# A change to a kernel

A Trainium2 kernel in raw Bass. Each change is traced through the code before it is run; then its result is given, and at the end why.

## The inputs

From the reference program:

~~~python
D_MODEL = 1024
BATCH = 1
SEQ = 1024
DEPTH = 2
DEC_BATCH = 8
DEC_SEQ = 4
PAST_LEN = 256
PAGE_SIZE = 128
N_A_LAYERS = DEPTH // 2
N_B_LAYERS = DEPTH - N_A_LAYERS
SGU_CHUNK = 128
SGU_GROUPS = 8
SGU_GROUP_DIM = D_MODEL // SGU_GROUPS
N_HEADS = 16
HEAD_DIM = D_MODEL // N_HEADS
SB_BLOCK = 128
SB_BIAS_INIT = -8.0
D_FF = ((8 * D_MODEL // 3 + 255) // 256) * 256
NORM_EPS = 1e-6
kernel_name = 'yoco_sgu_stickbreaking_decode_step'
_drawn_inputs = setup_inputs
def setup_inputs(seed: int = 0) -> dict:
    key = jax.random.key(seed)
    ks = jax.random.split(key, 24)
    n_pages = PAST_LEN // PAGE_SIZE
    n_used = DEC_BATCH * n_pages
    n_phys = (n_used * 5) // 4
    def w(k, shape, fan_in):
        return jax.random.normal(k, shape, jnp.float32) * (fan_in ** -0.5)
    def gain(k, shape):
        return 1.0 + 0.02 * jax.random.normal(k, shape, jnp.float32)
    perm = jax.random.permutation(ks[4], n_phys)[:n_used]
    page_table = perm.reshape(DEC_BATCH, n_pages).astype(jnp.int32)
    return {
        'x_prompt': jax.random.normal(ks[0], (BATCH, SEQ, D_MODEL), jnp.float32),
        'x_sample': jax.random.normal(ks[1], (DEC_BATCH, DEC_SEQ, D_MODEL), jnp.float32),
        'cache_k': jax.random.normal(ks[2], (n_phys, PAGE_SIZE, N_HEADS, HEAD_DIM), jnp.float32),
        'cache_v': jax.random.normal(ks[3], (n_phys, PAGE_SIZE, N_HEADS, HEAD_DIM), jnp.float32),
        'page_table': page_table,
        'norm_mix_g': gain(ks[5], (DEPTH, D_MODEL)),
        'a_w_in': w(ks[6], (N_A_LAYERS, D_MODEL, 2 * D_MODEL), D_MODEL),
        'a_v_g': gain(ks[7], (N_A_LAYERS, D_MODEL)),
        'a_ws': w(ks[8], (N_A_LAYERS, SGU_GROUPS, SGU_CHUNK, SGU_CHUNK), SGU_CHUNK),
        'a_bs': 1.0 + 0.02 * jax.random.normal(ks[9], (N_A_LAYERS, SGU_GROUPS, SGU_CHUNK), jnp.float32),
        'a_w_out': w(ks[10], (N_A_LAYERS, D_MODEL, D_MODEL), D_MODEL),
        'kv_norm_g': gain(ks[11], (D_MODEL,)),
        'w_k': w(ks[12], (D_MODEL, D_MODEL), D_MODEL),
        'w_v': w(ks[13], (D_MODEL, D_MODEL), D_MODEL),
        'b_w_q': w(ks[14], (N_B_LAYERS, D_MODEL, D_MODEL), D_MODEL),
        'b_sb_bias': SB_BIAS_INIT + 0.1 * jax.random.normal(ks[21], (N_B_LAYERS, N_HEADS), jnp.float32),
        'b_w_o': w(ks[15], (N_B_LAYERS, D_MODEL, D_MODEL), D_MODEL),
        'norm_ffn_g': gain(ks[16], (DEPTH, D_MODEL)),
        'w_gate': w(ks[17], (DEPTH, D_MODEL, D_FF), D_MODEL),
        'w_up': w(ks[18], (DEPTH, D_MODEL, D_FF), D_MODEL),
        'w_down': w(ks[19], (DEPTH, D_FF, D_MODEL), D_FF),
        'norm_final_g': gain(ks[20], (D_MODEL,)),
    }
def setup_inputs(seed=0):
    import zlib
    import numpy as np
    out = dict(_drawn_inputs(seed))
    spreads = {}
    factors = {'cache_k': 6.479,
     'cache_v': 5.131,
     'a_v_g': 8.328,
     'a_bs': 4.701,
     'kv_norm_g': 7.724,
     'b_w_q': 4.004,
     'b_sb_bias': 8.0,
     'norm_ffn_g': 3.193,
     'norm_final_g': 8.565}
    for name, (base, spread) in spreads.items():
        noise = np.random.default_rng([zlib.crc32(name.encode()), seed]).standard_normal(out[name].shape)
        drawn = base * np.exp(spread * noise) if base else spread * noise
        out[name] = __import__('jax').numpy.asarray(drawn.astype(out[name].dtype))
    for name, factor in factors.items():
        out[name] = (out[name] * factor).astype(out[name].dtype)
    return out
~~~

## The kernel

This version passes the check below. Parts that the changes do not touch are left out, as marked.

~~~python
from contextlib import ExitStack
import concourse.bass as bass
from concourse import mybir
P = 128
F32 = mybir.dt.float32
F32R = mybir.dt.float32r
BF16 = mybir.dt.bfloat16
I32 = mybir.dt.int32
ALU = mybir.AluOpType
ACT = mybir.ActivationFunctionType
D = 1024
KT = D // P
SEQ = 1024
DB, DL = 8, 4
RS = DB * DL
R = SEQ + RS
RT = SEQ // P
NC = 3
CH = R // NC
HEADS, HD = 16, 64
PAIRS = HEADS // 2
DFF = 2816
FT = DFF // P
FG = FT // 2
PAST, PAGE = 256, 128
PAGES = PAST // PAGE
EPS = 1e-6
TB = 512
# ... lines 29 to 37 stand in the diff
T_KQV = T_FFN[0] + 4 * FG + 8 * FG
T_O = T_KQV + 3
T_FFN[1] = T_O + KT
# ... lines 41 to 51 left out
G_MIX0, G_MIX1, G_V, G_KV, G_FFN0, G_FFN1, G_FINAL = range(7)
# ... lines 53 to 56 left out
def freed_by():
    f = {}
    for n in range(KT):
# ... lines 60 to 68 stand in the diff
        for g in range(FG - 1):
            for n in range(4):
                f[q0 + 4 + 6 * g + n] = t0 + 4 + 12 * g + n + 1
            f[q0 + 8 + 6 * g] = f[q0 + 9 + 6 * g] = t0 + 4 + 12 * g + 12
        f[q0 + 6 * FG - 2] = f[q0 + 6 * FG - 1] = t0 + 12 * FG
    return f
FREED = freed_by()
STEPS = [(b, j, max(0, P * j - TB * b)) for b in (1, 0) for j in range((b + 1) * TB // P - 1, -1, -1)]
NS = len(STEPS)
FIRST = [s for s in range(NS) if s == 0 or STEPS[s - 1][0] != STEPS[s][0]]
# ... lines 79 to 94 left out
O_AT = 4
def aux_at(p, item, more=True):
# ... lines 97 to 100 left out
SC = DB * 2 * DL
def lagging(p, c, s, lag):
    if s >= lag:
        return (p, c, s - lag) if s - lag < NS else None
    return (p - 1, 1 - c, s - lag + NS) if not isinstance(p, int) or p > 0 else None
def yoco_step(nc, x_prompt, x_sample, cache_k, cache_v, page_table, norm_mix_g, a_w_in, a_v_g, a_ws, a_bs, a_w_out,
              kv_norm_g, w_k, w_v, b_w_q, b_sb_bias, b_w_o, norm_ffn_g, w_gate, w_up, w_down, norm_final_g,
              y_prompt, y_sample, k_prompt, v_prompt, k_sample, v_sample, sgu_v):
    ds = bass.ds
    n_phys = cache_k.shape[0]
    with ExitStack() as ctx:
        def sb(name, shape, dt=F32, where=ctx):
            return where.enter_context(nc.sbuf_tensor(name, shape, dt))
        def sem(name):
            return ctx.enter_context(nc.semaphore(name))
# ... lines 116 to 125 left out
        w_raw = sb("w_raw", [P, 2, D])
        w_hi = sb("w_hi", [P, 2, D], F32R)
        w_lo = sb("w_lo", [P, 2, D], F32R)
# ... lines 129 to 135 left out
        gains = sb("gains", [P, 7 * KT])
        ones_col = sb("ones_col", [P, KT])
# ... lines 138 to 144 left out
        with ExitStack() as sgu:
# ... lines 146 to 158 left out
            r_v = sb("r_v", [P, R], where=sgu)
        far = ExitStack()
        in_hi = sb("in_hi", [P, KT, R], F32R, far)
        in_lo = sb("in_lo", [P, KT, R], F32R, far)
# ... lines 163 to 168 stand in the diff
            s_sp = s_a = s_fn
            s_bias = sb("s_bias", [1, DB, 2, DL], where=tail)
            s_mask = sb("s_mask", [RS, DB, 2, DL], where=tail)
            page_ids = sb("page_ids", [1, DB * PAGES], I32, tail)
# ... lines 173 to 180 left out
        with ExitStack() as att:
            sp = sb("sp", [P, 2, 2, TB], where=att)
            sp_part = sb("sp_part", [P, 2, 2, TB], F32R, att)
            a_part = sb("a_part", [P, 2, 2, TB], F32R, att)
            zb = sb("zb", [P, 3, 2, TB], where=att)
# ... lines 186 to 198 left out
        FFN_TILES = (ffn0_tiles, ffn1_tiles)
        with ExitStack() as fin:
            y_t = sb("y_t", [P, KT, R], where=fin)
# ... lines 202 to 207 stand in the diff
        const_in = sem("const_in")
        gain_in = sem("gain_in")
        ws_in_s = sem("ws_in_s")
        x_in_s = [sem(f"x_in_s{i}") for i in range(RT + 1)]
        raw_in = [sem("raw_in0"), sem("raw_in1")]
        pool_const = sem("pool_const")
# ... lines 214 to 219 stand in the diff
        aux_out = sem("aux_out")
        sq_done = sem("sq_done")
        sq_added = sem("sq_added")
# ... lines 223 to 258 left out
        a_done = sem("a_done")
        a_split = sem("a_split")
# ... lines 261 to 266 left out
        chunk_done = sem("chunk_done")
# ... lines 268 to 285 left out
        y_act = sem("y_act")
        y_out = sem("y_out")
        def chunks(ap):
# ... lines 289 to 302 stand in the diff
        ys2 = y_sample.rearrange("b l d -> (b l) d")
        sgu2 = sgu_v[0].rearrange("b l d -> (b l) d")
        ck2, cv2 = (t.rearrange("n s h d -> n s (h d)") for t in (cache_k, cache_v))
        block = ctx.enter_context(nc.Block())
        @block.sync
        def _(sync):
            row = 0
            for g in (norm_mix_g, a_v_g, kv_norm_g, norm_ffn_g, norm_final_g):
                src = g.rearrange("l (k p) -> (l k) p", p=P) if len(g.shape) == 2 else g.rearrange("(k p) -> k p", p=P)
                sync.dma_start(gain_rows[row:row + src.shape[0], :], src).then_inc(gain_in, 16)
# ... lines 313 to 319 left out
            def load(q, src, par):
                if not isinstance(q, int) or q >= 2:
                    sync.wait_ge(w_ready, q - 1)
                dst = w_raw[:, par, :]
                if len(src.shape) == 3:
                    dst = dst.rearrange("p (k m) -> p k m", k=KT)
                sync.dma_start(dst, src).then_inc(raw_in[par], 16)
            load(Q_SGU, col_slab(w_in0, KT), 0)
            load(Q_SGU + 1, col_slab(w_in0, KT + 1), 1)
            sync.dma_start(bs_b[:].rearrange("p g t -> p (g t)"),
                           a_bs.rearrange("o g t -> o (g t)").to_broadcast([P, KT * P])).then_inc(const_in, 16)
            sync.dma_start(head_bias[:], b_sb_bias.to_broadcast([P, HEADS])).then_inc(const_in, 16)
# ... lines 332 to 335 left out
            with sync.Fori(1, KT // 2) as i:
                for c in range(2):
                    load(Q_SGU + 2 * i + c, col_slab(w_in0, KT + 2 * i + c), c)
            with sync.Fori(0, KT // 2) as i:
                for c in range(2):
                    load(Q_SGU + KT + 2 * i + c, col_slab(w_in0, 2 * i + c), c)
# ... lines 342 to 367 stand in the diff
            sync.wait_ge(ids_in, 16)
            def load_page(cache, p, n, dst, landed, used=None, value=None):
                page = sync.value_load(page_ids[0:1, n:n + 1], min_val=0, max_val=n_phys - 1)
                if used is not None:
                    sync.wait_ge(used, value)
                sync.dma_start(dst, cache[ds(page, 1), :, ds(p * P, P)].rearrange("o s n -> (o s) n"))\
                    .then_inc(landed, 16)
            def k_pages(p, rnd, turned=None):
                for n in range(PG * rnd, PG * rnd + PG):
                    load_page(ck2, p, n, k_page[:, n % (2 * PG), :], kp_in[rnd % 2],
                              aux_done if n == PG * rnd and turned is not None else None, turned)
            def v_pages(p, used=None):
                for n in range(DB * PAGES):
                    load_page(cv2, p, n, v_page[:, n, :], vp_in, s_pv if n == 0 and used is not None else None, used)
# ... lines 382 to 393 stand in the diff
                    sync.wait_ge(o_out, 2 * p)
# ... lines 395 to 413 stand in the diff
                if n >= 3:
                    sync.wait_ge(in_ready, 32 + n - 2)
                sync.dma_start(o_back[:, n % 3, :], o_dram[n]).then_inc(o_in[n % 3], 16)
            sync.wait_ge(z_done, NS * PAIRS)
            sync.wait_ge(s_scored, 4 * PAIRS)
            sync.wait_ge(in_ready, 32 + PAIRS - 1)
# ... lines 420 to 429 stand in the diff
            sync.wait_ge(y_out, 16 * (RT + 1))
        @block.gpsimd
        def _(pool):
            gp = nc.gpsimd
# ... lines 434 to 439 left out
            gp.memset(ws_s[:], 0.0).then_inc(pool_const, 1)
# ... lines 441 to 451 left out
            gp.tensor_copy(mask_b[:], scratch[:, 0:P]).then_inc(pool_const, 1)
            for n in range(2):
                pool.wait_ge(aux_out, X_LOAD + 2 + n)
                part = ws_t[:, 4 * n:4 * n + 4, :]
                gp.affine_select(out=part, in_=part, pattern=[[0, 4], [1, P]], compare_op=ALU.is_ge, fill=0.0,
                                 base=0, channel_multiplier=-1).then_inc(ws_masked, 1)
            def split(q, step, i, par, gain, scaled, ring=2, used=tile_done):
# ... lines 459 to 465 stand in the diff
                raw = w_raw[:, par, :].rearrange("p (k m) -> p k m", k=KT)
                hi, lo = (x.rearrange("p (k m) -> p k m", k=KT) for x in slot(q))
                if gain is None:
                    one = ones_col[:].unsqueeze(2).to_broadcast([P, KT, P])
                    gp.tensor_tensor(hi, raw, one, ALU.mult).then_inc(w_hi_done, 1)
                else:
                    g8 = gains[:, KT * gain:KT * gain + KT].unsqueeze(2).to_broadcast([P, KT, P])
                    gp.tensor_tensor(hi, raw, g8, ALU.mult).then_inc(w_hi_done, 1)
                    gp.tensor_tensor(raw, raw, g8, ALU.mult).then_inc(w_scaled, 1)
                    pool.wait_ge(w_scaled, scaled)
                pool.wait_ge(w_hi_done, at + 1)
                gp.tensor_tensor(lo, raw, as32(hi), ALU.subtract).then_inc(w_ready, 1)
            scaled = 0
# ... lines 479 to 485 left out
            with pool.Fori(0, 2) as i:
                for c in range(2):
                    split(Q_SGU + 12 + c, 2, i, c, G_MIX0, scaled + 2 * i + c + 1)
            scaled += 4
            for n in range(2):
                split(Q_WOUT + n, 0, 0, n, None, 0)
# ... lines 492 to 510 stand in the diff
                             fill=MASKED, base=0, channel_multiplier=-1).then_inc(s_mask_done, 1)
# ... lines 512 to 580 stand in the diff
            def bank_free(t):
                if not isinstance(t, int) or t >= 2:
# ... lines 583 to 590 stand in the diff
                        pe.wait_ge(in_ready, first_input + k + 1)
                    ks = slice(k * P, k * P + P)
                    for n, (w, x) in enumerate(((hi, source[0]), (hi, source[1]), (lo, source[0]))):
                        for c in range(NC):
                            last = mm(out[:, c, 0:CH], w[:, ks], x[:, k, c * CH:c * CH + CH],
                                      start=(k == 0 and n == 0), stop=(k == KT - 1 and n == 2))
                last.then_inc(tile_done, 1)
# ... lines 598 to 600 left out
            def row_sums(event):
                pe.wait_ge(sq_added, KT * (event + 1))
# ... lines 603 to 607 left out
            def to_rows(src, x, par):
                for rnd in range(3):
                    aux_free(x + rnd)
                    bank = aux[:, (par + rnd) % 2, :]
                    if rnd < 2:
                        for c in range(4):
                            at = (4 * rnd + c) * P
# ... lines 615 to 627 left out
            for r in range(RT):
                pe.wait_ge(x_in_s[r], 16)
                for n in range(2):
                    x = 3 + 2 * r + n
                    aux_free(x)
                    for c in range(4):
                        at = (4 * n + c) * P
# ... lines 635 to 680 left out
            def projections(t0, q0, first_input, source):
                project(t0, 0, q0, q0, first_input, source)
                project(t0 + 1, 1, q0 + 1, q0 + 1, source=source)
                with pe.Fori(1, KT // 2) as i:
                    for c in range(2):
                        project(t0 + 2 * i + c, c, q0 + 2 * i + c, q0 + c, source=source)
# ... lines 687 to 725 left out
            def scores(p, c, s):
                b, j, c0 = STEPS[s]
# ... lines 728 to 743 left out
            def take_later(p, c, s):
                b, j, c0 = STEPS[s]
                pe.wait_ge(sp_split, NS * p + s + 1)
                first = s in FIRST
# ... lines 748 to 754 left out
            def carry(p, c, s):
                if s not in CARRY:
                    return
                b, j, c0 = STEPS[s]
# ... lines 759 to 764 left out
            def values(p, c, s):
                b, j, c0 = STEPS[s]
# ... lines 767 to 769 left out
                first = s in FIRST
# ... lines 771 to 784 left out
            def sample_scores(p, c, rnd):
                pe.wait_ge(aux_out, aux_at(p, ("p", rnd), not isinstance(p, int) or p < PAIRS - 1) + 1)
                for i in range(PG):
                    b, j = divmod(PG * rnd + i, PAGES)
                    at = j * SC + b * 2 * DL
# ... lines 790 to 796 left out
            def x_turn(p, c, item, more):
                order = X_ORDER if more else [x for x in X_ORDER if x[0] == "p"]
                at = order.index(item)
                kind, r = item
                if at == 0:
                    pe.wait_ge(aux_out, X_ATT + NA * p)
                elif order[at - 1][0] == "c":
                    pe.wait_ge(chunk_out, 9 * p + order[at - 1][1] + 1)
                else:
# ... lines 806 to 814 stand in the diff
                        for m, (w, x) in enumerate(((hi, in_hi), (hi, in_lo), (lo, in_hi))):
                            last = mm(xb[:, 0:CW[chunk]], w[:, ks], x[:, k, cols],
                                      start=(k == 0 and m == 0), stop=(k == KT - 1 and m == 2), skip_group_check=True)
                    last.then_inc(chunk_done, 1)
# ... lines 819 to 823 left out
                else:
                    pe.wait_ge(chunk_out, 9 * p + (0 if kind == "k" else 6) + r + 1)
# ... lines 826 to 847 left out
            def sample_values(p, c, half):
# ... lines 849 to 852 left out
                for n in range(half * DB, half * DB + DB):
                    b, j = divmod(n, PAGES)
                    at = b * 2 * DL
# ... lines 856 to 859 left out
            def pair(p, c, more=True):
                for s in range(NS + (0 if more else 2)):
                    if s < NS:
                        scores(p, c, s)
                    if s in X1 and (more or X1[s][0] == "p"):
                        x_turn(p, c, X1[s], more)
                    if s == S_VALUES[1]:
                        sample_values(p, c, 1)
                    at = lagging(p, c, s, 1)
                    if at is not None:
                        take_later(*at)
                    if s in X2 and (more or X2[s][0] == "p"):
                        x_turn(p, c, X2[s], more)
                    sample(p, c, s)
                    if s == S_VALUES[0]:
                        sample_values(p, c, 0)
                    for lag, work in ((2, values), (1, carry)):
                        at = lagging(p, c, s, lag)
                        if at is not None:
                            work(*at)
            def rows_of_first(x, src, ready):
                pe.wait_ge(tile_out, ready)
                for rnd in range(3):
# ... lines 883 to 889 stand in the diff
                    rows_of_first(X_KV, k_first, T_KQV + 1)
            rows_of_first(X_KV + 3, scratch, T_KQV + 3)
            pe.wait_ge(s_mask_done, 3)
            pair(0, 0)
            with pe.Fori(0, (PAIRS - 2) // 2) as i:
                for c in range(2):
# ... lines 896 to 902 stand in the diff
            pe.wait_ge(sq_added, KT * 6)
            aux_free(X_FINAL)
# ... lines 905 to 909 left out
        def _(act):
            fn = nc.scalar.activation
            def squares(k, src, buf, src_sem, value):
                act.wait_ge(src_sem, value)
                if not isinstance(k, int) or k >= 2:
                    act.wait_ge(sq_added, k - 1)
                fn(buf, src, ACT.Square).then_inc(sq_done, 1)
            def rms(event):
                for c in range(NC):
                    x = X_NORM[event] + c
                    act.wait_ge(aux_done, x + 1)
                    fn(scratch[:, c * CH:c * CH + CH], aux[:, x % 2, 0:CH], ACT.Sqrt, bias=eps[:, 0:1],
                       scale=-1.0 / D).then_inc(aux_out, 1)
# ... lines 923 to 1131 left out
            def pair(p, c, more=True):
                act.wait_ge(bias_done, p + 1)
                for s in range(NS + (0 if more else 2)):
                    for lag, work in ((2, weights), (0, biased), (0, exp_part)):
                        at = lagging(p, c, s, lag) if lag or s < NS else None
                        if at is not None:
                            work(*at)
                        if s == V_SPLIT and work == weights:
                            v_high(p)
                    if more and s - 1 in CHUNK_STEP and CHUNK_STEP[s - 1] < 6:
                        k_high(p, c, CHUNK_STEP[s - 1])
                    if not more and s - O_AT in range(PAIRS - 1):
                        n = s - O_AT
                        act.wait_ge(o_in[n % 3], 16 * (n // 3 + 1))
                        act.wait_ge(chunk_done, 9 * (PAIRS - 1))
                        high(o_back[:, n % 3, :], n)
                    if s in X1 and X1[s][0] == "p":
                        turned(p, c, X1[s], more)
                    if s == S_LOG:
                        act.wait_ge(s_m, p + 1)
                        fn(s_fn[:], s_fn[:], ACT.Exp).then_inc(s_e, 1)
                        act.wait_ge(s_e, p + 1)
                        fn(s_fn[:], s_fn[:], ACT.Ln, bias=1.0).then_inc(s_l, 1)
                    if s == S_EXP:
                        act.wait_ge(s_c, p + 1)
                        fn(s_a[:].rearrange("p j n -> p (j n)"), zs, ACT.Exp).then_inc(s_ad, 1)
                    if s == OUT1:
                        crossed(p, 1)
                    if s == OUT0 and (not isinstance(p, int) or p > 0):
                        crossed(p - 1, 0)
                    if s < NS:
                        log_part(p, c, s)
                    if s in X2 and (more or X2[s][0] == "p"):
                        turned(p, c, X2[s], more)
# ... lines 1166 to 1207 left out
        def _(dve):
# ... lines 1209 to 1331 left out
            def capped(p, c, s):
                b, j, c0 = STEPS[s]
                dve.wait_ge(zb_done, NS * p + s + 1)
                if s >= 2 or not isinstance(p, int) or p > 0:
                    dve.wait_ge(sp_split, NS * p + s - 1)
                vec.tensor_scalar(sp[:, s % 2, :, c0:TB], zb[:, s % 3, :, c0:TB], SP_CAP, None, ALU.min)                    .then_inc(m_done, 1)
            def softplus(p, c, s):
                b, j, c0 = STEPS[s]
                z = sp[:, s % 2, :, c0:TB]
                dve.wait_ge(l_done, NS * p + s + 1)
                vec.tensor_tensor(z, zb[:, s % 3, :, c0:TB], z, ALU.max).then_inc(sp_done, 1)
            def softplus_split(p, c, s):
                b, j, c0 = STEPS[s]
                z = sp[:, s % 2, :, c0:TB]
                hi, lo = (sp_part[:, x, :, c0:TB] for x in range(2))
                if s > 0 and s - 1 in CARRY:
                    dve.wait_ge(carry_done, NCARRY * p + CARRY.index(s - 1) + 1)
                elif s > 0 or not isinstance(p, int) or p > 0:
                    dve.wait_ge(c_done, NS * p + s)
                dve.wait_ge(sp_done, NS * p + s + 1)
# ... lines 1352 to 1357 stand in the diff
                dve.wait_ge(c_done, NS * p + s + 1)
                vec.tensor_tensor(z, ps[:, 2:4, c0:TB], z, ALU.add).then_inc(t_done, 1)
            def chunk_evicted(p, c, r):
                n, chunk = divmod(r, NC)
                w = CW[chunk]
                dst = staged[:, chunk].rearrange("p c m -> p (c m)")[:, 0:w]
# ... lines 1364 to 1370 left out
                dve.wait_ge(chunk_done, 9 * p + r + 1)
                vec.tensor_tensor(dst, aux[:, 0, 0:w], r_row[:, CS[chunk]:CS[chunk] + w], ALU.mult).then_inc(chunk_out, 1)
            def k_low(p, c, r):
                n, chunk = divmod(r, NC)
                src = staged[:, chunk].rearrange("p c m -> p (c m)")
                cols = slice(CS[chunk], CS[chunk] + CP[chunk])
                dve.wait_ge(kq_hi, 6 * (p + 1) + r + 1)
                if chunk == 2:
                    if n == 0:
                        vec.tensor_copy(k_s[:, 1 - c, :], src[:, 2 * P:2 * P + RS]).then_inc(k_s_done, 1)
                    else:
                        vec.tensor_copy(q_s[:], src[:, 2 * P:2 * P + RS])
                vec.tensor_tensor(kq[:, 1 - c, (K_LO, Q_LO)[n], cols], src[:, 0:CP[chunk]],
                                  as32(kq[:, 1 - c, (K_HI, Q_HI)[n], cols]), ALU.subtract).then_inc(kq_ready, 1)
            def v_low(p):
                dve.wait_ge(v_hi_done, p + 1)
                vec.tensor_tensor(v_part[:, :, 1:3, :], v_row[:, 0:RT, :].rearrange("p c (e d) -> p c e d", e=2),
                                  as32(v_part[:, :, 0:4:3, :]), ALU.subtract).then_inc(v_ready, 1)
# ... lines 1389 to 1394 left out
            def sample_out(p):
                dve.wait_ge(s_pv, p + 1)
                for e in range(2):
                    rows = slice(HD * e, HD * e + HD)
                    src = aux[rows, 1, 3 * SC:4 * SC].rearrange("p (b c) -> p b c", b=DB)
# ... lines 1400 to 1402 left out
            def pair(p, c, more=True):
                if not isinstance(p, int) or p > 0:
                    dve.wait_ge(s_scored, 4 * p)
                vec.tensor_copy(pair_bias[:, c, :], head_bias[:, ds(2 * p, 2)]).then_inc(bias_done, 1)
                for e in range(2):
                    rows = slice(HD * e, HD * e + HD)
                    vec.tensor_scalar(q_blk[rows, :, DL * e:DL * e + DL],
                                      q_s[rows, :].rearrange("p (b l) -> p b l", b=DB), HD ** -0.5, None, ALU.mult)\
# ... lines 1411 to 1417 stand in the diff
                        softplus_split(*at)
                    if s == V_SPLIT:
# ... lines 1420 to 1425 stand in the diff
                        out(p, 1)
                    if s == S_CAP:
                        dve.wait_ge(s_scored, 4 * p + 4)
                        vec.tensor_scalar(s_fn[:].rearrange("p j n -> p (j n)"), zs, SP_CAP, None, ALU.min)\
                            .then_inc(s_m, 1)
                    if s == S_SOFT:
                        dve.wait_ge(s_l, p + 1)
                        vec.tensor_tensor(s_sp[:].rearrange("p j n -> p (j n)"), zs,
                                          s_fn[:].rearrange("p j n -> p (j n)"), ALU.max).then_inc(s_spd, 1)
                    if more and s - 2 in CHUNK_STEP and CHUNK_STEP[s - 2] < 6:
                        k_low(p, c, CHUNK_STEP[s - 2])
                    if more and s in CHUNK_STEP:
                        chunk_evicted(p, c, CHUNK_STEP[s])
                    if at is not None:
                        logits(*at)
                    if s == S_VALUES[1]:
                        sample_out(p)
                if not more:
                    out(p, 0)
            def first_low(n, src):
                dve.wait_ge(kq_hi, 3 * n + 3)
                vec.tensor_tensor(kq[:, 0, (K_LO, Q_LO)[n], :], src[:, 0:SEQ], as32(kq[:, 0, (K_HI, Q_HI)[n], :]),
                                  ALU.subtract).then_inc(kq_ready, 3)
# ... lines 1449 to 1492 left out
    for i, shape in enumerate(_OUTS):
# ... lines 1494 to 1497 left out
~~~

## The check

Each version is built for the chip and then run in the instruction-level simulator with its race detector on. The run must end, and the outputs must be finite and agree with the reference within bounds. A version can fail by a data race, a semaphore race, a deadlock, NaN or inf, wrong values, a read of memory that it has not written, or a refusal by the build. The simulator fills memory that was never written with NaN and refuses most reads of bytes that still belong to an earlier tile. The race detector takes semaphore waits and drains, with what follows from them, as order. Queue order serves between TensorE's matmuls and transposes, except in the row-tile case below; on another engine it does not order a compute instruction's write after an earlier compute instruction's read, whatever the distance. It also counts as data races, when nothing orders them, two engines on one PSUM bank and 32-partition quadrant, reads included; two matmuls from different row tiles of one tiling mode into one bank and quadrant; and two Pool instructions in which different Q7 cores both read or both write the same 16 partitions, the cores being counted from each operand's start partition. A wait on an engine's compute instruction covers its earlier compute instructions. Most reads of SBUF or PSUM bytes last written under another tensor's name are refused, padding included.

## Change 1, to the kernel above

~~~diff
--- before.py
+++ after.py
@@ -29,9 +29,18 @@
 SP_CAP = 40.0
 MASKED = -float(2 ** 100)
 Q_SGU, Q_WOUT = 0, 16
-Q_FFN = [24, 24 + 6 * FG + 24 + 8]
-Q_KQV = Q_FFN[0] + 6 * FG
-Q_O = Q_KQV + 3 * PAIRS
+Q_FFN = [24, 24 + 6 * FG]
+Q_END = Q_FFN[1] + 6 * FG
+R_O = 3 * PAIRS
+HALF = D // 2
+JOBS = ([(R_O + n // 2, n % 2) for n in range(12)] + [(n // 2, n % 2) for n in range(2 * R_O)]
+        + [(R_O + n // 2, n % 2) for n in range(12, 2 * KT)])
+NJ = len(JOBS)
+J_KQV = 12
+def kept_at(r):
+    if not isinstance(r, int) or r < R_O:
+        return r + J_KQV // 2
+    return JOBS.index((r, 0)) // 2
 T_SGU = 0
 T_WOUT = T_SGU + 3 * KT
 T_FFN = [T_WOUT + KT, 0]
@@ -60,9 +69,6 @@
         f[Q_SGU + n] = T_SGU + n + 1
         f[Q_SGU + KT + n] = T_SGU + tile_of_gate(n)[0] + 1
         f[Q_WOUT + n] = T_WOUT + n + 1
-        f[Q_O + n] = T_O + n + 1
-    for n in range(3 * PAIRS):
-        f[Q_KQV + n] = T_KQV + n + 1 if n < 3 else NC * (n - 3) + NC
     for q0, t0 in zip(Q_FFN, T_FFN):
         for n in range(4):
             f[q0 + n] = t0 + n + 1
@@ -163,6 +169,10 @@
         with ExitStack() as tail:
             mix_sq = sb("mix_sq", [P, R], where=tail)
         with ExitStack() as tail:
+            pre_raw = sb("pre_raw", [P, HALF], where=tail)
+            pre_hi = sb("pre_hi", [P, HALF], F32R, tail)
+            pre_lo = sb("pre_lo", [P, HALF], F32R, tail)
+        with ExitStack() as tail:
             v_row = sb("v_row", [P, RT + 1, P], where=tail)
             q_blk = sb("q_blk", [P, DB, 2 * DL], where=tail)
             s_fn = sb("s_fn", [P, 3, SC], where=tail)
@@ -202,6 +212,8 @@
             y_row = sb("y_row", [P, RT, D], where=fin)
         h_dram = nc.dram_tensor("h_kept", (KT, P, R), F32, kind="Internal").ap()
         o_dram = nc.dram_tensor("o_kept", (PAIRS - 1, P, R), F32, kind="Internal").ap()
+        kept_hi = nc.dram_tensor("kept_hi", (NJ // 2, P, D), F32R, kind="Internal").ap()
+        kept_lo = nc.dram_tensor("kept_lo", (NJ // 2, P, D), F32R, kind="Internal").ap()
         ys_row = r_row[0:RS, 0:D]
         ps = ctx.enter_context(nc.psum_tensor("ps", [P, 6, TB], F32))
         aux = ctx.enter_context(nc.psum_tensor("aux", [P, 2, TB], F32))
@@ -214,6 +226,12 @@
         w_scaled = sem("w_scaled")
         w_hi_done = sem("w_hi_done")
         w_ready = sem("w_ready")
+        pre_in = sem("pre_in")
+        pre_hi_done = sem("pre_hi_done")
+        pre_scaled = sem("pre_scaled")
+        pre_ready = sem("pre_ready")
+        pre_out = sem("pre_out")
+        slab_in = [sem("slab_in0"), sem("slab_in1")]
         tile_done = sem("tile_done")
         tile_out = sem("tile_out")
         aux_done = sem("aux_done")
@@ -289,14 +307,20 @@
             return ap.rearrange("p (c j) -> p c j", c=NC)
         def slot(q):
             for q0, tiles in zip(Q_FFN, FFN_TILES):
-                if q0 <= q < q0 + 6 * FG and (q - q0) % 4 >= 2 or q == Q_KQV == q0 + 6 * FG:
+                if q0 <= q < q0 + 6 * FG and (q - q0) % 4 >= 2:
                     return tiles[0][:, (q - q0) % 2], tiles[1][:, (q - q0) % 2]
             return w_hi[:, q % 2], w_lo[:, q % 2]
+        def slab_slot(r):
+            if r < 2:
+                return FFN_TILES[0][0][:, r], FFN_TILES[0][1][:, r]
+            return w_hi[:, r % 2], w_lo[:, r % 2]
         def as32(ap):
             return ap.bitcast(F32)
         w_in0, w_out0 = a_w_in[0], a_w_out[0]
         col_slab = lambda w, n: w[:, ds(n * P, P)].rearrange("(k p) m -> p k m", p=P)
         row_slab = lambda w, n: w[ds(n * P, P), :]
+        half_slab = lambda w, n, half: (w[half * HALF:half * HALF + HALF, ds(n * P, P)]
+                                        .rearrange("(k p) m -> p k m", p=P))
         rows_of = lambda ap: ap.rearrange("(c p) m -> p c m", p=P)
         kp2, vp2 = (t[0].rearrange("s h d -> s (h d)") for t in (k_prompt, v_prompt))
         ks2, vs2 = (t.rearrange("b l h d -> (b l) (h d)") for t in (k_sample, v_sample))
@@ -342,26 +366,60 @@
             with sync.Fori(0, KT // 2) as i:
                 for c in range(2):
                     load(Q_WOUT + 2 * i + c, col_slab(w_out0, 2 * i + c), c)
-            def ffn_loads(layer):
-                q0, wg, wu, wd = Q_FFN[layer], w_gate[layer], w_up[layer], w_down[layer]
-                for n in range(4):
-                    load(q0 + n, col_slab(wu if n % 2 else wg, n // 2), n % 2)
-                with sync.Fori(0, FG - 1) as g:
-                    for n in range(4):
-                        load(q0 + 4 + 6 * g + n, col_slab(wu if n % 2 else wg, 2 * g + 2 + n // 2), n % 2)
-                    for n in range(2):
-                        load(q0 + 8 + 6 * g + n, row_slab(wd, 2 * g + n), n)
-                for n in range(2):
-                    load(q0 + 6 * FG - 2 + n, row_slab(wd, FT - 2 + n), n)
-            ffn_loads(0)
+            def ffn_load(layer, n, i=0, par=None):
+                q, wg, wu, wd = Q_FFN[layer] + n + 12 * i, w_gate[layer], w_up[layer], w_down[layer]
+                if n < 4:
+                    load(q, col_slab(wu if n % 2 else wg, n // 2), n % 2)
+                    return
+                g, m = divmod(n - 4, 6)
+                if m < 4 and n < 6 * FG - 2:
+                    load(q, col_slab(wu if m % 2 else wg, 4 * i + 2 * g + 2 + m // 2), n % 2)
+                else:
+                    load(q, row_slab(wd, 4 * i + (2 * g + m - 4 if n < 6 * FG - 2 else n - 6 * FG + FT)), n % 2)
             kqv = (w_k, b_w_q[0], w_v)
-            for n in range(3):
-                load(Q_KQV + n, col_slab(kqv[n], 0), n % 2)
+            def store_part(j, i=0):
+                at, half = j // 2 + 6 * i, j % 2
+                sync.wait_ge(pre_ready, j + 12 * i + 1)
+                for kept, part in ((kept_hi, pre_hi), (kept_lo, pre_lo)):
+                    dst = kept[ds(at, 1)].rearrange("o p d -> (o p) d")
+                    sync.dma_start(dst[:, half * HALF:half * HALF + HALF], part[:]).then_inc(pre_out, 16)
+            def load_part(j, i=0):
+                r, half = JOBS[j]
+                src = half_slab(b_w_o[0], r - R_O, half) if r >= R_O else half_slab(kqv[r % 3], r // 3 + 2 * i, half)
+                sync.dma_start(pre_raw[:].rearrange("p (k m) -> p k m", k=KT // 2), src).then_inc(pre_in, 16)
+            for n in range(16):
+                ffn_load(0, n)
+                if n == 4:
+                    sync.wait_ge(sq_added, 3 * KT)
+                    load_part(0)
+                if n > 4:
+                    store_part(n - 5)
+                    load_part(n - 4)
+            with sync.Fori(0, (FG - 3) // 2) as i:
+                for c in range(12):
+                    ffn_load(0, 16 + c, i)
+                    store_part(J_KQV + c - 1, i)
+                    load_part(J_KQV + c, i)
+            for n in range(2):
+                ffn_load(0, 6 * FG - 2 + n)
+                for m in range(2):
+                    store_part(NJ - 5 + 2 * n + m)
+                    load_part(NJ - 4 + 2 * n + m)
+            store_part(NJ - 1)
+            sync.wait_ge(pre_out, 32 * NJ)
+            def slab(r, slot_r, par, used, value):
+                sync.wait_ge(used, value)
+                for dst, kept in zip(slab_slot(slot_r), (kept_hi, kept_lo)):
+                    sync.dma_start(dst, kept[ds(kept_at(r), 1)].rearrange("o p d -> (o p) d"))\
+                        .then_inc(slab_in[par], 16)
+            for r in range(2):
+                slab(r, r, r, tile_done, FREED[Q_FFN[0] + 6 * FG - 4 + r])
             for n in range(KT):
                 sync.wait_ge(tile_out, T_KQV - KT + n + 1)
                 sync.dma_start(h_dram[n], h[:, n, :]).then_inc(h_kept, 16)
-            for n in range(2):
-                load(Q_KQV + 3 + n, col_slab(kqv[n], 1), (3 + n) % 2)
+            for r in (2, 3):
+                sync.wait_ge(slab_in[r % 2], 32)
+                slab(r, r, r % 2, tile_done, T_KQV)
             sync.wait_ge(tile_done, T_KQV)
             sync.wait_ge(sq_added, 4 * KT)
             sync.dma_start(page_ids[:], page_table.rearrange("(o b) n -> o (b n)", o=1)).then_inc(ids_in, 16)
@@ -382,12 +440,9 @@
             for rnd in range(2):
                 k_pages(0, rnd)
             v_pages(0)
-            def pair(p, c, k_slab=True, more=True):
-                q = Q_KQV + 3 * (p + 1)
-                par = (Q_KQV + 3 * (c + 1)) % 2
-                if more:
-                    load(q + 2, col_slab(w_v, p + 1), par)
-                    load(q + 3, col_slab(w_k, p + 2) if k_slab else col_slab(b_w_o[0], 0), 1 - par)
+            slab(4, 4, 0, tile_done, T_KQV + 3)
+            def pair(p, c, more=True):
+                r, r_of = 3 * p + 5, 3 * c + 5
                 for rnd in (2, 3):
                     k_pages(p, rnd, aux_at(p, ("p", rnd - 2), more) + 1)
                 if not isinstance(p, int) or p > 0:
@@ -395,19 +450,18 @@
                     sync.wait_ge(s_out, p)
                     sync.dma_start(o_dram[ds(p - 1, 1)].rearrange("o p r -> (o p) r"), o_t[:]).then_inc(o_kept, 16)
                 if more:
-                    load(q + 4, col_slab(b_w_q[0], p + 2) if k_slab else col_slab(b_w_o[0], 1), par)
+                    slab(r, r_of, r_of % 2, chunk_done, 9 * p + 3)
                     for rnd in (0, 1):
                         k_pages(p + 1, rnd, aux_at(p, ("p", rnd + 2)) + 1)
+                    for n in (1, 2):
+                        slab(r + n, r_of + n, (r_of + n) % 2, chunk_done, 9 * p + 3 + 3 * n)
                     v_pages(p + 1, p + 1)
             pair(0, 0)
             with sync.Fori(0, (PAIRS - 4) // 2) as i:
                 for c in range(2):
                     pair(2 * i + c + 1, 1 - c)
-            pair(PAIRS - 3, (PAIRS - 3) % 2)
-            pair(PAIRS - 2, (PAIRS - 2) % 2, k_slab=False)
-            pair(PAIRS - 1, (PAIRS - 1) % 2, more=False)
-            for n in range(2, 4):
-                load(Q_O + n, col_slab(b_w_o[0], n), n % 2)
+            for p in range(PAIRS - 3, PAIRS):
+                pair(p, p % 2, more=p < PAIRS - 1)
             sync.wait_ge(z_done, NS * (PAIRS - 1))
             for n in range(PAIRS - 1):
                 sync.wait_ge(o_kept, 16 * (n + 1))
@@ -420,10 +474,17 @@
             sync.wait_ge(h_kept, 16 * KT)
             for n in range(KT):
                 sync.dma_start(h[:, n, :], h_dram[n]).then_inc(h_back[n], 16)
-            with sync.Fori(2, KT // 2) as i:
-                for c in range(2):
-                    load(Q_O + 2 * i + c, col_slab(b_w_o[0], 2 * i + c), c)
-            ffn_loads(1)
+            for n in range(2):
+                ffn_load(1, n)
+            for n in range(2, KT):
+                slab(R_O + n, R_O + n, n % 2, tile_done, T_O + n - 1)
+            for n in range(2, 4):
+                ffn_load(1, n)
+            with sync.Fori(0, (FG - 1) // 2) as i:
+                for c in range(12):
+                    ffn_load(1, 4 + c, i)
+            for n in range(2):
+                ffn_load(1, 6 * FG - 2 + n)
             for c in range(Y_DVE):
                 sync.wait_ge(y_dve, c + 1)
                 sync.dma_start(y_prompt[0, c * P:c * P + P, :], y_row[:, c, :]).then_inc(y_out, 16)
@@ -459,7 +520,7 @@
                 at = q + step * i
                 half = at // 2 if isinstance(at, int) else q // 2 + (step // 2) * i
                 pool.wait_ge(raw_in[par], 16 * (half + 1))
-                if q >= 2:
+                if q >= 2 and ring is not None:
                     f = FREED[q - ring]
                     pool.wait_ge(used, f if isinstance(i, int) and i == 0
                                  else f + (FREED[q - ring + step] - f) * i)
@@ -492,19 +553,41 @@
             with pool.Fori(0, 3) as i:
                 for c in range(2):
                     split(Q_WOUT + 2 + c, 2, i, c, None, 0)
-            def ffn_splits(layer):
-                q0 = Q_FFN[layer]
-                for n in range(16):
-                    if n == 2:
-                        pool.wait_ge(tile_done, (T_WOUT, T_O)[layer] + KT)
-                    split(q0 + n, 0, 0, n % 2, None, 0, 2 if n < 2 else 4)
-                with pool.Fori(0, (FG - 3) // 2) as i:
-                    for c in range(12):
-                        split(q0 + 16 + c, 12, i, c % 2, None, 0, 4)
-                for n in range(16 + 6 * (FG - 3), 6 * FG):
-                    split(q0 + n, 0, 0, n % 2, None, 0, 4)
-            ffn_splits(0)
-            pool.wait_ge(sq_added, 3 * KT)
+            def job(j, i=0):
+                r, at = JOBS[j][0], j + 12 * i
+                first = (JOBS[j][1]) * KT // 2
+                pool.wait_ge(pre_in, 16 * (at + 1))
+                if j > 0:
+                    pool.wait_ge(pre_out, 32 * at)
+                raw, hi, lo = (x[:].rearrange("p (k m) -> p k m", k=KT // 2) for x in (pre_raw, pre_hi, pre_lo))
+                if r >= R_O:
+                    one = ones_col[:, 0:KT // 2].unsqueeze(2).to_broadcast([P, KT // 2, P])
+                    gp.tensor_tensor(hi, raw, one, ALU.mult).then_inc(pre_hi_done, 1)
+                    pool.wait_ge(pre_hi_done, at + 1)
+                else:
+                    g = KT * (G_MIX1 if r % 3 == 1 else G_KV) + first
+                    factor = gains[:, g:g + KT // 2].unsqueeze(2).to_broadcast([P, KT // 2, P])
+                    gp.tensor_tensor(hi, raw, factor, ALU.mult).then_inc(pre_hi_done, 1)
+                    gp.tensor_tensor(raw, raw, factor, ALU.mult).then_inc(pre_scaled, 1)
+                    pool.wait_ge(pre_hi_done, at + 1)
+                    pool.wait_ge(pre_scaled, at - J_KQV + 1)
+                gp.tensor_tensor(lo, raw, as32(hi), ALU.subtract).then_inc(pre_ready, 1)
+            q0 = Q_FFN[0]
+            for n in range(16):
+                if n == 2:
+                    pool.wait_ge(tile_done, T_WOUT + KT)
+                split(q0 + n, 0, 0, n % 2, None, 0, 2 if n < 2 else 4)
+                if n >= 4:
+                    job(n - 4)
+            with pool.Fori(0, (FG - 3) // 2) as i:
+                for c in range(12):
+                    split(q0 + 16 + c, 12, i, c % 2, None, 0, 4)
+                    job(J_KQV + c, i)
+            for n in range(2):
+                split(q0 + 6 * FG - 2 + n, 0, 0, n % 2, None, 0, 4)
+                for m in range(2):
+                    job(NJ - 4 + 2 * n + m)
+            pool.wait_ge(pre_out, 32 * NJ)
             gp.memset(s_mask[:], 0.0).then_inc(s_mask_done, 1)
             pool.wait_ge(s_mask_done, 1)
             gp.affine_select(out=s_mask[:], in_=s_mask[:], pattern=[[DL, DB], [0, 2], [1, DL]], compare_op=ALU.is_gt,
@@ -512,69 +595,21 @@
             pool.wait_ge(s_mask_done, 2)
             gp.affine_select(out=s_mask[:], in_=s_mask[:], pattern=[[-DL, DB], [0, 2], [0, DL]], compare_op=ALU.is_ge,
                              fill=MASKED, base=0, channel_multiplier=1).then_inc(s_mask_done, 1)
-            for n in range(2):
-                scaled += 1
-                split(Q_KQV + n, 0, 0, n, (G_KV, G_MIX1)[n], scaled, 4 if n == 0 else 2)
-            for n in range(2, 5):
-                scaled += 1
-                split(Q_KQV + n, 0, 0, n % 2, (G_KV, G_MIX1, G_KV)[n % 3], scaled, 4 if n == 2 else 2)
-            def split_part(part, i, at, gain, n_scaled, used):
-                q, half, par = at + 6 * i, at // 2 + 3 * i, at % 2
-                raw = w_raw[:, par, :].rearrange("p (k m) -> p k m", k=KT)
-                hi, lo = (x[:, par, :].rearrange("p (k m) -> p k m", k=KT) for x in (w_hi, w_lo))
-                if gain is None:
-                    factor = ones_col[:].unsqueeze(2).to_broadcast([P, KT, P])
-                else:
-                    factor = gains[:, KT * gain:KT * gain + KT].unsqueeze(2).to_broadcast([P, KT, P])
-                if part == 0:
-                    pool.wait_ge(raw_in[par], 16 * (half + 1))
-                    pool.wait_ge(chunk_done, used)
-                    gp.tensor_tensor(hi, raw, factor, ALU.mult).then_inc(w_hi_done, 1)
-                elif part == 1 and gain is not None:
-                    gp.tensor_tensor(raw, raw, factor, ALU.mult).then_inc(w_scaled, 1)
-                elif part == 2:
-                    if gain is not None:
-                        pool.wait_ge(w_scaled, n_scaled)
-                    pool.wait_ge(w_hi_done, q + 1)
-                    gp.tensor_tensor(lo, raw, as32(hi), ALU.subtract).then_inc(w_ready, 1)
-            def a_low(p, c, s):
-                b, j, c0 = STEPS[s]
-                pool.wait_ge(a_done, NS * p + s + 1)
-                gp.tensor_tensor(a_part[:, 1, :, c0:TB], zb[:, s % 3, :, c0:TB], as32(a_part[:, 0, :, c0:TB]),
-                                 ALU.subtract).then_inc(a_split, 1)
             def o_low(n):
                 pool.wait_ge(hi_done, 32 + n + 1)
                 gp.tensor_tensor(in_lo[:, n, :], o_back[:, n % 3, :], as32(in_hi[:, n, :]), ALU.subtract)\
                     .then_inc(in_ready, 1)
-            def pair(i, at, last_slabs=False, more=True):
-                p, c = 2 * i + at, at % 2
-                q = Q_KQV + 3 * (at + 1)
-                for s in range(NS + (0 if more else 2)):
-                    lag = lagging(p, c, s, 2)
-                    if lag is not None:
-                        a_low(*lag)
-                    if s in (0, 1) and at > 0:
-                        split_part(s + 1, i, q + 1, G_MIX1 if more else None, scaled + 3 * p, 9 * p)
-                    if more and s in (4, 5, 6):
-                        split_part(s - 4, i, q + 2, G_KV, scaled + 3 * p + 1, 9 * p + 3)
-                    if more and s in (7, 8, 9):
-                        split_part(s - 7, i, q + 3, None if last_slabs else G_KV, scaled + 3 * p + 2, 9 * p + 6)
-                    if more and s == 11:
-                        split_part(0, i, q + 4, None if last_slabs else G_MIX1, scaled + 3 * p + 3, 9 * p + 9)
-                    if not more and s - O_AT in range(PAIRS - 1):
-                        o_low(s - O_AT)
-            pair(0, 0)
-            with pool.Fori(0, (PAIRS - 4) // 2) as i:
-                for c in range(2):
-                    pair(i, 1 + c)
-            pair(0, PAIRS - 3)
-            pair(0, PAIRS - 2, last_slabs=True)
-            pair(0, PAIRS - 1, more=False)
-            scaled += 3 * (PAIRS - 2) + 1
-            with pool.Fori(0, 3) as i:
-                for c in range(2):
-                    split(Q_O + 2 + c, 2, i, c, None, 0)
-            ffn_splits(1)
+            for n in range(PAIRS - 1):
+                o_low(n)
+            q0 = Q_FFN[1]
+            for n in range(4):
+                pool.wait_ge(tile_done, T_O + KT - 1 + min(n, 1))
+                split(q0 + n, 0, 0, n % 2, None, 0, None)
+            for n in range(4, 6):
+                split(q0 + n, 0, 0, n % 2, None, 0, 4)
+            with pool.Fori(0, (FG - 1) // 2) as i:
+                for c in range(12):
+                    split(q0 + 6 + c, 12, i, c % 2, None, 0, 4)
         @block.tensor
         def _(pe):
             mm = nc.tensor.matmul
@@ -583,8 +618,10 @@
                     pe.wait_ge(tile_out, t - 1)
             def project(t, par, q, slab, first_input=None, source=(in_hi, in_lo)):
                 pe.wait_ge(w_ready, q + 1)
+                project_from(slot(slab), t, par, first_input, source)
+            def project_from(parts, t, par, first_input=None, source=(in_hi, in_lo)):
                 bank_free(t)
-                hi, lo = slot(slab)
+                hi, lo = parts
                 out = ps[:, 3 * par:3 * par + 3, :]
                 for k in range(KT):
                     if first_input is not None:
@@ -806,9 +843,10 @@
                     pe.wait_ge(aux_out, aux_at(p, order[at - 1], more) + 1)
                 if kind == "c":
                     n, chunk = divmod(r, NC)
+                    r_of = 3 * (c + 1) + n
                     if chunk == 0:
-                        pe.wait_ge(w_ready, Q_KQV + 3 * (p + 1) + n + 1)
-                    hi, lo = slot(Q_KQV + 3 * (c + 3) + n)
+                        pe.wait_ge(slab_in[r_of % 2], 32 * (r_of // 2 + 1) + 48 * (p - c))
+                    hi, lo = slab_slot(r_of)
                     cols = slice(CS[chunk], CS[chunk] + CW[chunk])
                     for k in range(KT):
                         ks = slice(k * P, k * P + P)
@@ -883,7 +921,8 @@
                     aux_free(x + rnd)
                     turn_rows(aux[:, (x + rnd) % 2, :], src[:, CS[rnd]:CS[rnd] + CW[rnd]], rnd)
             for n in range(3):
-                project(T_KQV + n, (T_KQV + n) % 2, Q_KQV + n, Q_KQV + n, 24 if n == 0 else None)
+                pe.wait_ge(slab_in[n % 2], 32 * (n // 2 + 1))
+                project_from(slab_slot(n), T_KQV + n, (T_KQV + n) % 2, 24 if n == 0 else None)
                 if n == 0:
                     row_sums(3)
                 if n == 1:
@@ -896,7 +935,9 @@
                     pair(2 * i + c + 1, 1 - c)
             pair(PAIRS - 1, 1, more=False)
             pe.wait_ge(aux_out, X_NORM[4])
-            projections(T_O, Q_O, 32, far_in)
+            for n in range(KT):
+                pe.wait_ge(slab_in[n % 2], 32 * ((R_O + n) // 2 + 1))
+                project_from(slab_slot(R_O + n), T_O + n, n % 2, 32 if n == 0 else None)
             ffn(1, 40, 4, near_in)
             for n in range(KT - 2, KT):
                 result_to_rows(n)
@@ -1352,6 +1393,11 @@
                 vec.tensor_copy(hi, z).then_inc(sp_hi_done, 1)
                 dve.wait_ge(sp_hi_done, NS * p + s + 1)
                 vec.tensor_tensor(lo, z, as32(hi), ALU.subtract).then_inc(sp_split, 1)
+            def a_low(p, c, s):
+                b, j, c0 = STEPS[s]
+                dve.wait_ge(a_done, NS * p + s + 1)
+                vec.tensor_tensor(a_part[:, 1, :, c0:TB], zb[:, s % 3, :, c0:TB], as32(a_part[:, 0, :, c0:TB]),
+                                  ALU.subtract).then_inc(a_split, 1)
             def logits(p, c, s):
                 b, j, c0 = STEPS[s]
                 z = zb[:, s % 3, :, c0:TB]
@@ -1411,7 +1457,7 @@
                         .then_inc(q_blk_done, 1)
                 vec.tensor_scalar(s_bias[:], head_bias[0:1, ds(2 * p, 2)].unsqueeze(1).unsqueeze(3)
                                   .to_broadcast([1, DB, 2, DL]), -1.0, None, ALU.mult).then_inc(q_blk_done, 1)
-                for s in range(NS + (0 if more else 1)):
+                for s in range(NS + (0 if more else 2)):
                     at = lagging(p, c, s, 1)
                     if at is not None:
                         softplus(*at)
@@ -1420,6 +1466,9 @@
                         v_low(p)
                     if s < NS:
                         capped(p, c, s)
+                    before = lagging(p, c, s, 2)
+                    if before is not None:
+                        a_low(*before)
                     if s == OUT0 and (not isinstance(p, int) or p > 0):
                         out(p - 1, 0)
                     if s == OUT1:
~~~

### Trace

1. The diff, hunk by hunk:
- Constants: `Q_FFN = [24, 24 + 6 * FG]`, `JOBS`, `NJ`, `kept_at`. `FREED` loses its KQV and O entries.
- SBUF: `pre_raw`, `pre_hi`, `pre_lo` in a tail alias. DRAM: `kept_hi`, `kept_lo`. Semaphores: `pre_in`, `pre_hi_done`, `pre_scaled`, `pre_ready`, `pre_out`, `slab_in[2]`.
- Helpers: `slot` narrowed, `slab_slot` and `half_slab` added.
- Sync: `ffn_load` interleaved with `store_part` and `load_part`; `slab` reloads split weights from DRAM.
- Sync tail: the first two layer 1 loads, the O slabs from 2 on, then the other layer 1 loads.
- Pool: `ring=None` allowed in `split`; `job` added; the pair work is gone; `o_low` runs alone; the layer 1 splits form a new loop.
- PE: `project_from`, with waits on `slab_in`.
- DVE: `a_low` moved here, and the last pair runs two extra steps.

2. Job table. KT=8, PAIRS=8, so R_O=24. Jobs 0..11 are r=24..29, jobs 12..59 are r=0..23, jobs 60..63 are r=30,31; NJ=64. `kept_at(0)`=6, `kept_at(23)`=29, `kept_at(24)`=0, `kept_at(30)`=30, `kept_at(31)`=31. The stores use j//2+6i: j=11, i=1 gives 11, and global job 23 // 2 is 11. These agree.

3. Do sync and Pool hand over `pre_raw` safely? Sync loads job 0 at n=4, then for n=5..15 stores 0..10 and loads 1..11. The loop with i=0..3 stores 11..58 and loads 12..59. The tail stores 59..62, loads 60..63, then stores 63. `store_part` waits `pre_ready` >= j+1 before the next load, so Pool has finished reading raw. Pool waits `pre_out` >= 32*at before it overwrites hi and lo; only the full total satisfies that, as the Trainium skill's DMA page requires. `pre_scaled` at job 12 waits for 1, at job 59 for 48. Closed.

4. Does `pre_raw` clash with older data in the aliased tail? `load_part(0)` waits `sq_added` >= 3*KT. Whether `mix_sq` takes squares for the next norm stands in left-out lines, so nothing is concluded from it.

5. `kept_*` read after write: sync waits `pre_out` >= 32*64 before the first `slab`. Closed for all 64 pairs of stores.

6. Slab waits on PE. `slab_in` gains 32 per slab by parity. r=0: 32; r=1: 32; r=2: 64. For p=0, c=0, n=0: r=3, 32*(3//2+1)=64 on parity 1, which is slabs 1 and 3. For p=1, c=1, n=0: r=6, `r_of`=6, 32*4=128, slabs 0, 2, 4, 6. For p=2, c=0: 64+96=160, slabs 1, 3, 5, 7, 9 on parity 1. The counts match. Reuse at r=5 waits `chunk_done` 9p+3, after the three chunks of r=3. Closed.

7. Layer 1 raw counts: loads 0..89 give 45 per parity; q=90 waits for 16*46. Closed.

8. Layer 1 splits, n=0..3: `tile_done` >= T_O+7 for n=0, where slot 0 was last read by tile T_O+6, and T_O+8 for the others. Then n=4,5 use ring 4 with FREED[q0+0], FREED[q0+1] = t0+1, t0+2. Closed.

9. The new loop: `with pool.Fori(0, (FG - 1) // 2) as i: for c in range(12): split(q0 + 6 + c, 12, i, c % 2, None, 0, 4)`. FG=11, so i=0..4 and n=6..65. The wait is `f + (FREED[q - ring + step] - f) * i`, a straight line through the first two points. Is `FREED` straight over this range?
- c=0: entries n'=2, 14, 26, 38, 50. `f[q0 + n] = t0 + n + 1` gives f[2]=t0+3. n'=14 is 8+6*1, so t0+4+12+12=t0+28. n'=26 is t0+52, n'=38 is t0+76, n'=50 is t0+100.
- The first step is 25, the later ones 24. The emitted waits are t0+3, 28, 53, 78, 103.
- c=1: n'=3 gives t0+4, n'=15 gives t0+28; step 24, and n'=27 gives t0+52, matching.
- c=2: t0+5, then t0+29; straight.
So only c=0 overshoots. The layer 0 loop starts at n=16, whose n'=12 is already in the periodic part.

10. Is the overshoot only a delay? The slab split at c=0 is n=6+12i.
- i=2: n=30 = 4+6*4+2, so by FREED its tile is index t0+54. A wait for 53 needs only tiles up to t0+52, whose slabs are ready. It passes.
- i=3: n=42 = 4+6*6+2, tile index t0+78. The wait for 78 needs tiles up to t0+77, using slab 41 at latest. It passes, with no slack.
- i=4: n=54 = 4+6*8+2, tile index t0+102, since FREED[q0+54]=t0+103. The wait is `tile_done` >= t0+103, which includes tile t0+102 itself.

11. Can tile t0+102 finish without slab 54? `project` has `pe.wait_ge(w_ready, q + 1)`, and `w_ready` for q0+54 is raised only by the last instruction of that very split, behind the Pool wait. The FFN loop on PE is left out, but the FREED layout fixes it: four gate/up slabs take one tile each, two down slabs take eight, 12 per group, total 4+10*12+8=132=12*FG. `tile_done` rises once per tile in PE order, so it stays at t0+102. Sync cannot help: it carries raw loads only, and stalls at `w_ready` >= q-1 soon after.

12. DVE `a_low`: `a_done` and `a_split` counts are unchanged, and the last pair runs to s=NS+1, so the lag-2 call reaches step NS-1. `zb` and `a_part` in SBUF are legal there. Nothing fatal is seen.

13. Weighing: the DRAM staging and slab counts close. The Pool wait at i=4, c=0 of layer 1 asks for a tile that needs the slab Pool is about to make, on every schedule. The alias in step 4 is only possible. The forecast is a hang near the end of the second FFN.

Verdict before the run: it deadlocks (chance of passing: 4 in 100).

### Result

The version was refused by the build.

~~~text
ValueError: only gpsimd can initiate dmas that cast (dtypes that differ, or float32r to float32r), but attempted to cast in_=AP(tensor=SBTensorHandle(name='pre_hi', shape=VecI64([128, 512]), dtype=dt.float32r, base_partition=0, manual_sbuf_range=None, manual_base_name=None, donated_from=None), offset=0, ap=[[512, 128], [1, 512]], const_val=None, runtime_checks=(), dep_tracking_offset=None) to out=AP(tensor=DRamTensorHandle(name='kept_hi', shape=VecI64([32, 128, 1024]), dtype=dt.float32r, base_partition=0, manual_sbuf_range=None, manual_base_name=None, donated_from=None), offset=0, ap=[[1024, 128], [1, 512]], const_val=None, runtime_checks=(), dep_tracking_offset=None)
  line 1544, in kernel: yoco_step(nc, *args)
  line 331, in yoco_step: @block.sync
  line 396, in _: store_part(n - 5)
  line 385, in store_part: sync.dma_start(dst[:, half * HALF:half * HALF + HALF], part[:]).then_inc(pre_out, 16)
~~~

## Trying a fix

The message refuses a DMA issued by `sync` from `pre_hi` to `kept_hi`. Both are float32r, and float32r to float32r counts as a cast, which only gpsimd may issue; the Trainium skill's DMA page says the same. `store_part` reaches it first, at line 385, called from line 396. The `kept_lo` store and both reloads in `slab` have the same dtypes. The change set this off by moving split weights through DRAM. The copy must move bits unchanged, so the DRAM tensors become F32 and `as32` views the on-chip ends; that keeps queues and counts, which moving to gpsimd would not. Step 9's fault is still there: the line through t0+3 and t0+28 asks for t0+103 at slab 54. Starting the loop at slab 18 makes every ring entry periodic.

~~~diff
--- before.py
+++ after.py
@@ -213,6 +213,6 @@
         h_dram = nc.dram_tensor("h_kept", (KT, P, R), F32, kind="Internal").ap()
         o_dram = nc.dram_tensor("o_kept", (PAIRS - 1, P, R), F32, kind="Internal").ap()
-        kept_hi = nc.dram_tensor("kept_hi", (NJ // 2, P, D), F32R, kind="Internal").ap()
-        kept_lo = nc.dram_tensor("kept_lo", (NJ // 2, P, D), F32R, kind="Internal").ap()
+        kept_hi = nc.dram_tensor("kept_hi", (NJ // 2, P, D), F32, kind="Internal").ap()
+        kept_lo = nc.dram_tensor("kept_lo", (NJ // 2, P, D), F32, kind="Internal").ap()
         ys_row = r_row[0:RS, 0:D]
         ps = ctx.enter_context(nc.psum_tensor("ps", [P, 6, TB], F32))
@@ -383,5 +383,5 @@
                 for kept, part in ((kept_hi, pre_hi), (kept_lo, pre_lo)):
                     dst = kept[ds(at, 1)].rearrange("o p d -> (o p) d")
-                    sync.dma_start(dst[:, half * HALF:half * HALF + HALF], part[:]).then_inc(pre_out, 16)
+                    sync.dma_start(dst[:, half * HALF:half * HALF + HALF], as32(part[:])).then_inc(pre_out, 16)
             def load_part(j, i=0):
                 r, half = JOBS[j]
@@ -411,5 +411,5 @@
                 sync.wait_ge(used, value)
                 for dst, kept in zip(slab_slot(slot_r), (kept_hi, kept_lo)):
-                    sync.dma_start(dst, kept[ds(kept_at(r), 1)].rearrange("o p d -> (o p) d"))\
+                    sync.dma_start(as32(dst), kept[ds(kept_at(r), 1)].rearrange("o p d -> (o p) d"))\
                         .then_inc(slab_in[par], 16)
             for r in range(2):
@@ -606,9 +606,9 @@
                 pool.wait_ge(tile_done, T_O + KT - 1 + min(n, 1))
                 split(q0 + n, 0, 0, n % 2, None, 0, None)
-            for n in range(4, 6):
+            for n in range(4, 18):
                 split(q0 + n, 0, 0, n % 2, None, 0, 4)
-            with pool.Fori(0, (FG - 1) // 2) as i:
+            with pool.Fori(0, (FG - 3) // 2) as i:
                 for c in range(12):
-                    split(q0 + 6 + c, 12, i, c % 2, None, 0, 4)
+                    split(q0 + 18 + c, 12, i, c % 2, None, 0, 4)
         @block.tensor
         def _(pe):
~~~

Stores and reloads are now F32 at both ends and keep the bits that Pool rounded. The loop covers slabs 18 to 65 in 4 rounds of 12; its first wait runs t0+28, 52, 76, 100, each an entry of `FREED`. Semaphore counts and space stay as they were. Risks are a rule against float32r matmul operands written through an F32 view, and the open alias of step 4 between `mix_sq` and the three staging tensors. Passing is somewhat more likely than not. Chance of passing: 57 in 100.

The patched version passed the check.

The pass confirms that bit-preserving F32 copies on `sync` are accepted, and that the staging, the step 4 alias included, holds under the check; the patched version was not run on a chip. It cures the refused DMAs, keeps the DRAM staging and adds no wait to it; the new loop start adds twelve written-out splits. No run tested the loop hunk alone, so the deadlock of steps 9 to 11 rests on the recount.

## Why change 1 failed

The deciding rule comes from the build and the Trainium skill's DMA page: a float32r source is read as float32, so matching types do not avoid the cast. Before the change, the printed weight loads on the sync queue went into `w_raw`, which is `F32`, and Pool's `split` wrote `w_hi` and `w_lo`. `h_dram` and `o_dram` are `F32` too.

On a chip. The build refuses this version, so no program exists and nothing reaches a chip.

The trace in hindsight. Step 5 treated the `kept_*` round trip only as an ordering question and wrote "Closed for all 64 pairs of stores". Step 1 listed the tensors without their dtype. No step checked whether a sync DMA may carry `F32R`. The declarations of `kept_hi` and `pre_hi`, beside `sync.dma_start`, showed it.

The second fault named in steps 9 to 11 survives a recount. At i=4, c=0 the split of slab 54 waits for t0+103 tiles, and the tile at index t0+102 needs that slab; that this tile waits for it in the left-out FFN loop on PE is inferred from `FREED` and remains likely. The deadlock was not run, because the build stopped first. The patched version does not have the overshoot: it writes out n=4..17 and starts the loop at n=18, where every ring entry rises by 24 each trip.

Step 13 said that the DRAM staging closes, which held only for order and counts, and it ranked this hang first, although a build refusal comes before any run.

To carry over. When a change adds a DMA that an engine other than gpsimd issues, check the dtype at both ends: a float32r destination counts as a cast even from a float32r source, and only gpsimd may start it.
